# A change to a kernel

A Trainium2 kernel in raw Bass. Each change is traced through the code before it is run; then its result is given, and at the end why.

## The inputs

From the reference program:

~~~python
D_MODEL = 1024
BATCH = 1
SEQ = 512
DEPTH = 2
CHUNK = 64
HEAD_DIM = 64
N_HEADS = (D_MODEL // 2) // HEAD_DIM
N_KV_HEADS = N_HEADS // 4
Q_PER_KV = N_HEADS // N_KV_HEADS
ATTN_WIDTH = N_HEADS * HEAD_DIM
KV_WIDTH = N_KV_HEADS * HEAD_DIM
WINDOW = 128
WINDOW_CHUNKS = WINDOW // CHUNK
POOL_WINDOWS = (2, 4, 8, 16)
POOL_GROUPS = len(POOL_WINDOWS)
POOL_WIDTH = D_MODEL // 2
POOL_GROUP_DIM = POOL_WIDTH // POOL_GROUPS
D_FF = ((8 * D_MODEL // 3 + 255) // 256) * 256
IN_WIDTH = ATTN_WIDTH + 2 * KV_WIDTH + POOL_WIDTH + 2 * D_MODEL
ROPE_THETA = 10000.0
EPS = 1e-6
N_ADA = 9
kernel_name = "hybrid_swa_sink_pool_macaron_adaln"
_drawn_inputs = setup_inputs
def setup_inputs(seed: int = 0) -> dict:
    key = jax.random.key(seed)
    ks = jax.random.split(key, 20)
    f32 = jnp.float32
    def nrm(k, shape, scale):
        return jax.random.normal(k, shape, f32) * scale
    x = nrm(ks[0], (BATCH, SEQ, D_MODEL), 1.0)
    c = nrm(ks[1], (BATCH, D_MODEL), 1.0)
    start = jax.random.randint(ks[2], (BATCH, 1), 0, 64, dtype=jnp.int32) * CHUNK
    positions = start + jnp.arange(SEQ, dtype=jnp.int32)[None, :]
    return {
        "x": x,
        "c": c,
        "positions": positions,
        "w_ada": nrm(ks[3], (DEPTH, D_MODEL, N_ADA * D_MODEL), 0.5 * D_MODEL ** -0.5),
        "b_ada": nrm(ks[4], (DEPTH, N_ADA * D_MODEL), 0.02),
        "norm_g": 1.0 + nrm(ks[5], (DEPTH, 3, D_MODEL), 0.05),
        "w_ff1_up": nrm(ks[6], (DEPTH, D_MODEL, 2 * D_FF), D_MODEL ** -0.5),
        "w_ff1_down": nrm(ks[7], (DEPTH, D_FF, D_MODEL), D_FF ** -0.5),
        "w_in": nrm(ks[8], (DEPTH, D_MODEL, IN_WIDTH), D_MODEL ** -0.5),
        "q_norm_g": 1.0 + nrm(ks[9], (DEPTH, HEAD_DIM), 0.05),
        "k_norm_g": 1.0 + nrm(ks[10], (DEPTH, HEAD_DIM), 0.05),
        "sinks": nrm(ks[11], (DEPTH, N_HEADS), 0.5),
        "w_pool_grp": nrm(ks[12], (DEPTH, POOL_GROUPS, POOL_GROUP_DIM, POOL_GROUP_DIM), POOL_GROUP_DIM ** -0.5),
        "pool_scale": 1.0 + nrm(ks[13], (DEPTH, POOL_WIDTH), 0.1),
        "w_attn_o": nrm(ks[14], (DEPTH, ATTN_WIDTH, D_MODEL), ATTN_WIDTH ** -0.5),
        "w_pool_o": nrm(ks[15], (DEPTH, POOL_WIDTH, D_MODEL), POOL_WIDTH ** -0.5),
        "w_out": nrm(ks[16], (DEPTH, D_MODEL, D_MODEL), D_MODEL ** -0.5),
        "w_ff2_up": nrm(ks[17], (DEPTH, D_MODEL, 2 * D_FF), D_MODEL ** -0.5),
        "w_ff2_down": nrm(ks[18], (DEPTH, D_FF, D_MODEL), D_FF ** -0.5),
    }
def setup_inputs(seed=0):
    import zlib
    import numpy as np
    out = dict(_drawn_inputs(seed))
    spreads = {}
    factors = {'norm_g': 2.914, 'q_norm_g': 8.0, 'k_norm_g': 8.0, 'sinks': 8.0}
    for name, (base, spread) in spreads.items():
        noise = np.random.default_rng([zlib.crc32(name.encode()), seed]).standard_normal(out[name].shape)
        drawn = base * np.exp(spread * noise) if base else spread * noise
        out[name] = __import__('jax').numpy.asarray(drawn.astype(out[name].dtype))
    for name, factor in factors.items():
        out[name] = (out[name] * factor).astype(out[name].dtype)
    return out
~~~

## The kernel

This version passes the check below. Parts that the changes do not touch are left out, as marked.

~~~python
from contextlib import ExitStack
import numpy as np
import concourse.bass as bass
from concourse import mybir
F32 = mybir.dt.float32
F32R = mybir.dt.float32r
I32 = mybir.dt.int32
ALU = mybir.AluOpType
ACT = mybir.ActivationFunctionType
AX_X = mybir.AxisListType.X
P = 128
D = 1024
S = 512
DEPTH = 2
CHUNK = 64
N_CHUNKS = S // CHUNK
# ... lines 17 to 22 left out
D_FF = 2816
# ... lines 24 to 28 left out
HALF_FT = D_FF // P // 2
# ... lines 30 to 35 left out
STAGE_SLOTS, BANKS = 3, 5
STAGE_W = HALF_FT * 2 * P
HI_W = HALF_FT * P
AHEAD = 3
FF_TILES = 2 * HALF_FT + KT
FF_LOADS = FF_TILES // 2
T_K, T_V, T_P = 4, 5, 6
T_GA = T_P + len(POOL_WINDOWS)
T_GP = T_GA + KT
T_Y = T_GP + KT
T_OUT = T_Y + 2 * KT
MIX_TILES = T_OUT + KT
MIX_LOADS = ([(t, 2) for t in range(0, T_GA, 2)]
             + [(T_GA + 5 * j + t, k) for j in range(3) for t, k in ((0, 1), (1, 2), (3, 2))] + [(T_Y - 1, 1)]
             + [(t, 2) for t in range(T_Y, MIX_TILES, 2)])
assert all(a + k == b for (a, k), (b, _) in zip(MIX_LOADS, MIX_LOADS[1:]))
TILES = 4 * FF_TILES + MIX_TILES
LOADS = 4 * FF_LOADS + len(MIX_LOADS)
assert FF_TILES % BANKS == 0 and MIX_TILES % BANKS == 0
# ... lines 55 to 61 left out
FF_ADA = 3 * KT
MIX_ADA = 3 * 2 * KT
ADA_PIECES = 4 * FF_ADA + MIX_ADA
FF_GROUPS, MIX_GROUPS = 3, 6
ADA_GROUPS = 4 * FF_GROUPS + MIX_GROUPS
FF_STEPS = list(range(FF_ADA))
# ... lines 68 to 75 left out
U_STEPS = 2 * KT
FIRST = AHEAD
OUT_BANKS = 4
QK = (T_K, 0, 1, 2, 3)
ATT0 = T_P + 6
SOFT = 6 * N_CHUNKS
# ... lines 82 to 102 left out
def trunk(nc, x, c, positions, w_ada, b_ada, norm_g, w_ff1_up, w_ff1_down, w_in, q_norm_g, k_norm_g,
          sinks, w_pool_grp, pool_scale, w_attn_o, w_pool_o, w_out, w_ff2_up, w_ff2_down, consts, out):
    ctx = ExitStack()
    with ctx:
# ... lines 107 to 118 left out
        r_h = region(2 * HALF_FT * KB2)
# ... lines 120 to 123 left out
        stage = [at(f"stage{s}", [P, STAGE_W], F32, r_stage + s * STAGE_W * 4) for s in range(STAGE_SLOTS)]
        w_lo = [at(f"w_lo{s}", [P, STAGE_W], F32R, r_stage + s * STAGE_W * 4) for s in range(STAGE_SLOTS)]
# ... lines 126 to 131 left out
        h_hi = at("h_hi", [P, HALF_FT, S], F32R, r_h)
        h_lo = at("h_lo", [P, HALF_FT, S], F32R, r_h + HALF_FT * KB2)
        LO = HALF_FT - KT
        q_rot = at("q_rot", [P, N_CHUNKS, QPK, CHUNK], F32, r_h + KT * KB2)
        k_rot = at("k_rot", [P, N_KV, S], F32, r_h + (KT + QPK) * KB2)
        first_at = [r_h + s * D * 4 for s in range(HALF_FT)] + [r_u + (KT + 2 * s) * KB2 for s in range(4)] + [r_e]
# ... lines 138 to 141 left out
        prod = at("prod", [P, 2, S], F32, r_g + 2 * KB2)
# ... lines 143 to 209 left out
        hi_ready = sem("hi_ready")
        lo_ready = sem("lo_ready")
        tile_done = sem("tile_done")
        product_ready = sem("product_ready")
        silu_ready = sem("silu_ready")
        h_hi_ready = sem("h_hi_ready")
# ... lines 216 to 266 left out
        def tiles_before(l, i, half=0):
            return l * TILES + (0, 2 * FF_TILES, 2 * FF_TILES + MIX_TILES)[i] + half * FF_TILES
        def loads_before(l, i, half=0):
            per = (0, 2 * FF_LOADS, 2 * FF_LOADS + len(MIX_LOADS))
            return l * (LOADS // STAGE_SLOTS) + per[i] // STAGE_SLOTS + half * (FF_LOADS // STAGE_SLOTS)
        def x_before(l, i, half=0):
            return HX * (1 + l * 5 + (0, 2, 3)[i] + half)
        def adds_before(l, i, half=0):
            return (KT - 2) + l * 5 * (KT - 2) + (0, 2, 3)[i] * (KT - 2) + half * (KT - 2)
        def products_before(l, i, half):
            return l * 4 * HALF_FT + (0, 0, 2)[i] * HALF_FT + half * HALF_FT
        def pieces_before(l, i, half=0):
            return l * ADA_PIECES + (0, 2 * FF_ADA, 2 * FF_ADA + MIX_ADA)[i] + half * FF_ADA
        def groups_before(l, i, half=0):
            return l * ADA_GROUPS + (0, 2 * FF_GROUPS, 2 * FF_GROUPS + MIX_GROUPS)[i] + half * FF_GROUPS
        def sums_before(l, i, half=0):
# ... lines 283 to 286 left out
        def first_call(l, i, half=0):
# ... lines 288 to 292 left out
        def depth(kind, n):
            if kind == "ff":
                return KT if n < 2 * HALF_FT or n >= FF_TILES else HALF_FT
            return QPK if T_Y <= n < T_OUT else KT
        def slot_of(kind, n):
            if kind == "ff" or n >= MIX_TILES:
                if kind == "mix":
# ... lines 300 to 306 left out
        def stage_tile(t, kind, n):
            s, _, j = slot_of(kind, n)
            k = depth(kind, n)
            return t[s][:, 0:k * 2 * P].rearrange("p (k c) -> p k c", c=2 * P)[:, :, j * P:(j + 1) * P]
        def hi_tile(n, k):
            return w_hi[n % BANKS][:, 0:k * P].rearrange("p (k c) -> p k c", c=P)
# ... lines 313 to 316 left out
        def _(sp):
            def ff_half(l, i, half, up, down):
# ... lines 319 to 321 left out
                for n in range(FF_LOADS):
                    s = n % STAGE_SLOTS
                    dst = stage[s][:, :].rearrange("p (k c) -> p k c", c=2 * P)
                    sp.wait_ge(tile_done, tiles_before(l, i, half) + 2 * n - 5 + DONE)
                    if n < HALF_FT:
                        for j in range(2):
                            sp.dma_start(dst[:, 0:KT, j * P:(j + 1) * P],
                                         up_v[l, :, :, bass.ds((half * HALF_FT + n) * P + j * D_FF, P)]
                                         ).then_inc(loaded[s], LOADED // 2)
                    else:
                        m = 2 * (n - HALF_FT)
                        sp.dma_start(dst[:, :, :], down_v[l, :, bass.ds(half * HALF_FT, HALF_FT), m * P:(m + 2) * P]
                                     ).then_inc(loaded[s], LOADED)
                    while sent < FF_ADA and FF_STEPS[max(sent - 2, 0)] + 4 <= 2 * n:
                        ada_piece(l, i, half, sent)
                        sent += 1
                assert sent == FF_ADA
            def ada_piece(l, i, half, a):
                g, k = divmod(a, KT)
                src = w_ada.rearrange("l (k p) n -> l k p n", p=P)
                free = pieces_before(l, i, half) + a + 1
                first = V_ORDER[3 * i] * D
                if i < 2:
                    sp.wait_ge(ada_used, free)
                    sp.dma_start(ada_stage[a % 2][:, :], src[l, k, :, bass.ds(first + g * ADA_W + half * 3 * ADA_W, ADA_W)]
                                 ).then_inc(ada_in[a % 2], 16)
                    return
                def next_layer(column):
                    with sp.If(l < DEPTH - 1):
                        sp.wait_ge(ada_used, free)
                        sp.dma_start(ada_stage[a % 2][:, :], src[DEPTH - 1, k, :, column]).then_inc(ada_in[a % 2], 16)
                    with sp.Else():
                        sp.wait_ge(ada_used, free)
                        sp.sem_inc(ada_in[a % 2], 16)
                if g < 2:
                    with sp.If(half < 1):
                        sp.wait_ge(ada_used, free)
                        sp.dma_start(ada_stage[a % 2][:, :], src[l, k, :, first + g * ADA_W:first + (g + 1) * ADA_W]
                                     ).then_inc(ada_in[a % 2], 16)
                    with sp.Else():
                        next_layer(slice((g + 1) * ADA_W, (g + 2) * ADA_W))
                else:
                    next_layer(bass.ds(half * 3 * ADA_W, ADA_W))
            def mix(l):
# ... lines 366 to 370 left out
                for n, (t, k) in enumerate(MIX_LOADS):
                    s = n % STAGE_SLOTS
                    dst = stage[s][:, 0:KT * 2 * P].rearrange("p (k c) -> p k c", c=2 * P)
# ... lines 374 to 377 left out
                    sp.wait_ge(tile_done, tiles_before(l, 1) + last + DONE)
# ... lines 379 to 384 left out
                    elif t < T_Y:
                        col = {T_K: K_OFF}.get(t, P_OFF + (t - T_P) * P)
                        sp.dma_start(dst[:, :, 0:k * P], in_v[l, :, :, col:col + k * P]).then_inc(loaded[s], LOADED)
                    elif t < T_OUT:
                        m = (t - T_Y) // 2
# ... lines 390 to 400 left out
                    while sent < MIX_ADA and MIX_STEPS[max(sent - 2, 0)] + 3 <= t:
                        ada_piece(l, 1, 0, sent)
                        sent += 1
                while sent < MIX_ADA:
                    ada_piece(l, 1, 0, sent)
# ... lines 406 to 413 left out
            with sp.Fori(0, DEPTH) as l:
                with sp.Fori(0, 2) as half:
                    ff_half(l, 0, half, w_ff1_up, w_ff1_down)
                mix(l)
                with sp.Fori(0, 2) as half:
                    ff_half(l, 2, half, w_ff2_up, w_ff2_down)
            for s in range(2):
                sp.wait_ge(tile_done, DEPTH * TILES + 2 * s - 5 + DONE)
                sp.dma_start(stage[s][:, 0:KT * 2 * P].rearrange("p (k c) -> p k c", c=2 * P),
# ... lines 423 to 428 left out
            sp.wait_ge(stored, 16 * 2 * JT)
            for s in range(2):
                sp.wait_ge(loaded[s], LOADED * (DEPTH * LOADS // STAGE_SLOTS + 1))
        @block.gpsimd
        def _(pool):
            def low_part(kind, base, n):
                pool.wait_ge(hi_ready, base + n + 1)
                t = stage_tile(stage, kind, n)
                nc.gpsimd.tensor_tensor(stage_tile(w_lo, kind, n), t, hi_tile(n, depth(kind, n)),
                                        ALU.subtract).then_inc(lo_ready, 1)
            def window_sums(l, g):
                pool.wait_ge(mix_read, l * 26 + T_P + g + 1)
                if g:
                    pool.wait_ge(pool_mixed, (l * 4 + g) * 3)
                src = pool_in[g % 2]
                for i in range(g + 1):
                    step = 1 << i
                    done = l * 10 + g * (g + 1) // 2 + i
                    if i:
                        pool.wait_ge(pool_step, done)
                    nc.gpsimd.tensor_tensor(pool_s[i % 2][:, PAD:], src[:, PAD:], src[:, PAD - step:PAD + S - step],
                                            ALU.add).then_inc(pool_step, 1)
                    src = pool_s[i % 2]
            def u_low(l, i):
                for q in range(U_STEPS):
                    h, k = divmod(q, KT)
                    pool.wait_ge(u_hi_ready, (l * 3 + i) * U_STEPS + q + 1)
                    nc.gpsimd.tensor_tensor(u_lo[:, k, h * FH:(h + 1) * FH], u_f[:, q % 4, :],
                                            u_hi[:, k, h * FH:(h + 1) * FH], ALU.subtract).then_inc(u_lo_ready, 1)
            nc.gpsimd.memset(ones[:, :], 1.0).then_inc(pads_zeroed, 1)
            for n in range(1, AHEAD):
# ... lines 460 to 471 stand in the diff
                        pool.wait_ge(pads_zeroed, l * 4 + 5)
# ... lines 473 to 481 stand in the diff
                s, count, _ = slot_of(kind, n)
                act.wait_ge(loaded[s], LOADED * (loads + count))
                act.wait_ge(tile_done, tiles + n - BANKS + DONE)
                nc.scalar.activation(hi_tile(n, depth(kind, n)), stage_tile(stage, kind, n), ACT.Copy
                                     ).then_inc(hi_ready, 1)
            def square(x_count, m, adds):
                parts = [(m, slice(0, S))] if m < KT - 1 else [(m, slice(0, FH)), (m + 1, slice(FH, S))]
                for step, frames in parts:
                    act.wait_ge(x_updated, x_count + step + 1)
                    if 1 < m == step:
                        act.wait_ge(squares_added, adds + m - 1)
                    nc.scalar.activation((squares if m else sq_sum)[:, frames], x_t[:, m, frames], ACT.Square
                                         ).then_inc(squared, 1)
            def round_u(l, i):
                for q in range(U_STEPS):
                    h, k = divmod(q, KT)
                    act.wait_ge(u_f_ready, (l * 3 + i) * U_STEPS + q + 1)
                    nc.scalar.activation(u_hi[:, k, h * FH:(h + 1) * FH], u_f[:, q % 4, :], ACT.Copy
                                         ).then_inc(u_hi_ready, 1)
            def ff_half(l, i, half):
                tiles, loads = tiles_before(l, i, half), loads_before(l, i, half)
                for n in range(FF_TILES):
                    round_weights("ff", tiles, loads, n + AHEAD)
                    if n < 2 * HALF_FT and n % 2 == 0:
                        j = n // 2
                        act.wait_ge(tile_done, tiles + n + DONE)
                        if j >= 2:
# ... lines 509 to 514 stand in the diff
                if 1 <= a <= N_CHUNKS:
                    act.wait_ge(probs_turned, l * N_CHUNKS + a)
                    nc.scalar.activation(probs_t[:, :], ps6[:, :], ACT.Copy).then_inc(probs_kept, 1)
                if a < N_CHUNKS:
                    keys = slice(0, CHUNK) if a == 0 else slice(0, 2 * CHUNK)
                    act.wait_ge(soft_step, l * SOFT + soft_a(a))
                    for b in range(4):
                        nc.scalar.activation(probs[a % 2][:, b, keys], ps5[:, b * P:(b + 1) * P][:, keys], ACT.Exp,
                                             scale=HEAD ** -0.5, bias=neg_max[:, a % 2, b:b + 1],
                                             accum_out=e_sum[:, a % 2, b:b + 1]).then_inc(exp_ready, 1)
                    nc.scalar.activation(e_sink[:, a % 2, :], sink_d[:, a % 2, :], ACT.Exp).then_inc(exp_ready, 1)
            def mix(l):
                tiles, loads = tiles_before(l, 1), loads_before(l, 1)
                for n in range(MIX_TILES):
                    if not T_P <= n < T_Y:
                        round_weights("mix", tiles, loads, n + AHEAD)
                    if n == T_P:
                        for h in range(2):
                            act.wait_ge(v_turned, l * 2 + h + 1)
                            nc.scalar.activation(v_win[:, 4 * h:4 * h + 4, :].rearrange("p c d -> p (c d)"),
                                                 (ps6, ps7)[h][:, :], ACT.Copy).then_inc(v_kept, 1)
                    if n < 5:
                        act.wait_ge(mix_read, l * 26 + n + 1)
                        if n:
                            act.wait_ge(qk_summed, l * 5 + n)
                        nc.scalar.activation(squares[:, :], qk_raw[:, n, :], ACT.Square).then_inc(qk_squared, 1)
                    if T_GA <= n < T_Y:
                        g = n - T_GA
                        act.wait_ge(tile_done, tiles + n + DONE)
                        dst = gate_a[:, g, :] if g < KT else gate_p[g - KT][:, :]
                        if 3 <= g < KT:
                            act.wait_ge(rope_step, l * 15 + 15)
# ... lines 547 to 550 left out
                    if T_P <= n < T_Y:
                        round_weights("mix", tiles, loads, n + AHEAD)
# ... lines 553 to 583 left out
            for n in range(AHEAD):
                s, count, _ = slot_of("ff", n)
                act.wait_ge(loaded[s], LOADED * count)
                nc.scalar.activation(hi_tile(n, KT), stage_tile(stage, "ff", n), ACT.Copy).then_inc(hi_ready, 1)
            with act.Fori(0, DEPTH) as l:
                round_u(l, 0)
                with act.Fori(0, 2) as half:
                    ff_half(l, 0, half)
                round_u(l, 1)
                mix(l)
                round_u(l, 2)
                with act.Fori(0, 2) as half:
                    ff_half(l, 2, half)
            for t in range(1, 2 * JT, 2):
                h, j = divmod(t, JT)
                act.wait_ge(turned, KT + t + 1)
                nc.scalar.activation(out_rows[:, j, h * D // 2:(h + 1) * D // 2], bank[t % OUT_BANKS][:, :], ACT.Copy
                                     ).then_inc(turned_kept_act, 1)
        @block.vector
        def _(dve):
            def rsqrt_step(count, src, columns, over, step):
                v, y, t = nw_v[:, columns], nw_y[:, columns], nw_t[:, columns]
                if step:
                    dve.wait_ge(newton, count + step)
                if step == 0:
                    ins = nc.vector.tensor_scalar(v, src, 1.0 / over, EPS, ALU.mult, ALU.add)
                elif step == 1:
                    ins = nc.vector.tensor_scalar(y.bitcast(I32), v.bitcast(I32), 1, None, ALU.logical_shift_right)
                elif step == 2:
                    ins = nc.vector.tensor_scalar(y.bitcast(I32), y.bitcast(I32), -1.0, float(0x5F3759DF),
                                                  ALU.mult, ALU.add)
                elif step % 3 == 0:
                    ins = nc.vector.tensor_tensor(t, y, y, ALU.mult)
                elif step % 3 == 1:
                    ins = nc.vector.scalar_tensor_tensor(t, t, -0.5, v, ALU.mult, ALU.mult)
# ... lines 619 to 624 stand in the diff
                dve.wait_ge(ada_added, groups_before(l, i) + 1)
                both = shift_b[:, i, :, :].rearrange("p v k -> p (v k)")
                dve.wait_ge(vec_step, count)
                nc.vector.tensor_tensor(both, ada_sum[:, first:first + 2 * KT], lay[:, C_ADA + first:C_ADA + first + 2 * KT],
                                        ALU.add).then_inc(vec_step, 1)
                dve.wait_ge(vec_step, count + 1)
                nc.vector.scalar_tensor_tensor(scale[:, i, :], shift_b[:, i, 1, :], 1.0,
                                               lay[:, C_NORM + i * KT:C_NORM + (i + 1) * KT], ALU.add, ALU.mult
                                               ).then_inc(vec_step, 1)
                nc.vector.memset(ada_sum[:, first - KT:first + 2 * KT], 0.0).then_inc(vec_step, 1)
            def make_gate(l, i, half):
                at = 3 * i * KT
                count = 10 * l + (0, 4, 6)[i] + 2 * half
                dve.wait_ge(ada_added, groups_before(l, i) + 3)
                nc.vector.tensor_tensor(gate_v[:, :], ada_sum[:, at:at + KT], lay[:, C_ADA + at:C_ADA + at + KT], ALU.add
                                        ).then_inc(gate_step, 1)
                dve.wait_ge(gate_step, count + 1)
                nc.vector.tensor_scalar(gate[:, i, :], gate_v[:, :], 0.5, None, ALU.mult).then_inc(gate_step, 1)
                dve.wait_ge(gate_step, count + 2)
            def stats_step(call, sums, h, step):
                if step == 0:
                    dve.wait_ge(norm_summed, sums)
                rsqrt_step(newton_before(call), ps5[:, 2 * h:2 * h + 2], slice(2 * h, 2 * h + 2), D, step)
            def stats(call, sums, h):
                for step in range(NEWTON):
                    stats_step(call, sums, h, step)
            def normalise(l, i):
                base = (l * 3 + i) * U_STEPS
                def divide(q):
                    h, k = divmod(q, KT)
                    if k == 0:
                        dve.wait_ge(rstd_spread, (l * 3 + i) * 2 + h + 1)
                    if q >= 4:
                        dve.wait_ge(u_f_ready, base + q - 3)
# ... lines 659 to 661 left out
                def full(q):
                    h, k = divmod(q, KT)
                    dve.wait_ge(xn_ready, base + q + 1)
                    if q >= 4:
                        dve.wait_ge(u_lo_ready, base + q - 3)
# ... lines 667 to 681 left out
            def update_x(l, i, half, m, n, tiles):
# ... lines 683 to 686 left out
                if m < KT - 1:
                    dve.wait_ge(tile_done, tiles + n + DONE)
# ... lines 689 to 691 left out
                    return
                add_squares(x_count, m - 1, adds)
                dve.wait_ge(half_done, 5 * l + (0, 2, 3)[i] + half + 1)
                update(ps6, slice(0, FH))
                stats(first_call(l, i, half), sums_before(l, i, half) + 1, 0)
                dve.wait_ge(tile_done, tiles + n + DONE)
                update(bank[n % BANKS], slice(FH, S))
            def add_squares(x_count, m, adds):
                dve.wait_ge(squared, x_count + m + 1)
                if m >= 2:
                    dve.wait_ge(squares_added, adds + m - 1)
                nc.vector.tensor_tensor(sq_sum[:, :], sq_sum[:, :], squares[:, :], ALU.add).then_inc(squares_added, 1)
            def ada_piece(l, i, half, a):
                count, k = pieces_before(l, i, half), a % KT
                dve.wait_ge(ada_in[a % 2], 16 * (l * (ADA_PIECES // 2) + (0, FF_ADA, FF_ADA + MIX_ADA // 2)[i]
                                                 + half * (FF_ADA // 2) + a // 2 + 1))
                c_k = c_act[:, k:k + 1]
                if k == 0:
                    dve.wait_ge(ada_reduced, groups_before(l, i, half) + a // KT + 1)
                    nc.vector.tensor_scalar(ada_acc[:, :], ada_stage[a % 2][:, :], c_k, None, ALU.mult
                                            ).then_inc(ada_used, 1)
                else:
                    dve.wait_ge(ada_used, count + a + 2)
                    nc.vector.scalar_tensor_tensor(ada_acc[:, :], ada_stage[a % 2][:, :], c_k, ada_acc[:, :],
                                                   ALU.mult, ALU.add).then_inc(ada_used, 1)
            def ada_group(l, i, half, g):
                count = groups_before(l, i, half) + g
                dve.wait_ge(ada_reduced, count + 2)
                s = ada_sum[:, bass.ds(3 * i * KT + 4 * g + half * 12, 4)]
                nc.vector.tensor_tensor(s, s, ps7[:, 0:4], ALU.add).then_inc(ada_added, 1)
            def ff_half(l, i, half):
# ... lines 723 to 728 stand in the diff
                        dve.wait_ge(tile_done, tiles + n + DONE)
                        if j:
# ... lines 731 to 738 stand in the diff
                    if n >= 2 * HALF_FT:
                        update_x(l, i, half, n - 2 * HALF_FT, n, tiles)
                    if n and n % 8 == 0 and n // 8 <= FF_GROUPS:
# ... lines 742 to 748 stand in the diff
                nc.vector.tensor_copy(dst, bank[n % BANKS][:, :]).then_inc(mix_read, 1)
            def widen_rstd(l, i):
                if i:
                    dve.wait_ge(qk_spread, l * 5 + i)
                nc.vector.tensor_copy(rstd_b[:, :].rearrange("p (j c) -> p j c", c=HEAD),
                                      nw_y[:, 8 * QK[i]:8 * QK[i] + 8].unsqueeze(2).to_broadcast([P, 8, HEAD])
                                      ).then_inc(rstd_copied, 1)
            def norm_qk(l, i):
                dve.wait_ge(qk_spread, l * 5 + i + 1)
                g = C_KG if QK[i] == T_K else C_QG
                raw = qk_raw[:, QK[i], :]
                nc.vector.scalar_tensor_tensor(raw, ps6[:, :], lay[:, g:g + 1], raw, ALU.mult, ALU.mult
                                               ).then_inc(qk_normed, 1)
            def rope(l, i):
                count = l * 15 + 3 * i
                if i:
                    dve.wait_ge(rope_step, count)
                dve.wait_ge(qk_swapped, l * 5 + i + 1)
                nc.vector.tensor_tensor(rope_a[:, :], qk_raw[:, QK[i], :], cos_t[:, :], ALU.mult
                                        ).then_inc(rope_step, 1)
                nc.vector.tensor_tensor(rope_b[:, :], ps7[:, :], sin_t[:, :], ALU.mult).then_inc(rope_step, 1)
                dve.wait_ge(rope_step, count + 2)
                if QK[i] == T_K:
                    for g in range(N_KV):
                        r = slice(g * HEAD, (g + 1) * HEAD)
                        ins = nc.vector.tensor_tensor(k_rot[r, g, :], rope_a[r, :], rope_b[r, :], ALU.add)
                    ins.then_inc(rope_step, 1)
                else:
                    v = "p (c q) -> p c q"
                    nc.vector.tensor_tensor(q_rot[:, :, QK[i], :], rope_a[:, :].rearrange(v, q=CHUNK),
                                            rope_b[:, :].rearrange(v, q=CHUNK), ALU.add).then_inc(rope_step, 1)
            def pool_mix(l, g):
                dve.wait_ge(pool_step, l * 10 + (g + 1) * (g + 2) // 2)
                s, own, count = pool_s[g % 2], pool_in[g % 2], (l * 4 + g) * 3
                nc.vector.tensor_tensor(edge[:, :], s[:, PAD:2 * PAD], consts_s[:, K_CNT + g * PAD:K_CNT + (g + 1) * PAD],
                                        ALU.mult).then_inc(pool_mixed, 1)
                nc.vector.scalar_tensor_tensor(own[:, 2 * PAD:], s[:, 2 * PAD:], 1.0 / POOL_WINDOWS[g],
                                               own[:, 2 * PAD:], ALU.mult, ALU.subtract).then_inc(pool_mixed, 1)
                dve.wait_ge(pool_mixed, count + 2)
                nc.vector.tensor_tensor(own[:, PAD:2 * PAD], edge[:, :], own[:, PAD:2 * PAD], ALU.subtract
                                        ).then_inc(pool_mixed, 1)
            def pool_out(l, g):
                dve.wait_ge(pool_grouped, l * 4 + g + 1)
                count = (l * 4 + g) * 3
                nc.vector.tensor_scalar(pool_y[:, :], ps5[:, :], lay[:, C_POOL + g:C_POOL + g + 1], None, ALU.mult
                                        ).then_inc(pool_y_step, 1)
                dve.wait_ge(pool_y_step, count + 1)
                nc.vector.tensor_copy(h_hi[:, 4 + g, :], pool_y[:, :]).then_inc(pool_y_step, 1)
                dve.wait_ge(pool_y_step, count + 2)
                nc.vector.tensor_tensor(h_lo[:, LO + 4 + g, :], pool_y[:, :], h_hi[:, 4 + g, :], ALU.subtract
                                        ).then_inc(pool_y_step, 1)
            def attend(l, a):
                base = l * SOFT
                if a < N_CHUNKS:
                    keys = slice(0, CHUNK) if a == 0 else slice(0, 2 * CHUNK)
                    at_a = base + soft_a(a)
# ... lines 805 to 811 left out
                    nc.vector.tensor_tensor(sink_d[:, a % 2, :], neg_max[:, a % 2, :], neg_sink[:, :], ALU.subtract
                                            ).then_inc(soft_step, 1)
                if a >= 2:
                    ch = a - 2
                    dve.wait_ge(attended, l * N_CHUNKS + ch + 1)
                    count = (l * N_CHUNKS + ch) * 4
                    for g in range(N_KV):
                        r = slice(g * HEAD, (g + 1) * HEAD)
                        o = ps7[r, g * 256:(g + 1) * 256].rearrange("p (t q) -> p t q", q=CHUNK)
                        dst = h_hi[r, 0:QPK, ch * CHUNK:(ch + 1) * CHUNK]
                        nc.vector.tensor_copy(dst, o).then_inc(attn_step, 1)
                        dve.wait_ge(attn_step, count + 2 * g + 1)
                        nc.vector.tensor_tensor(h_lo[r, LO:LO + QPK, ch * CHUNK:(ch + 1) * CHUNK], o, dst, ALU.subtract
                                                ).then_inc(attn_step, 1)
                if a < N_CHUNKS:
                    dve.wait_ge(exp_ready, (l * N_CHUNKS + a + 1) * 5)
                    nc.vector.tensor_tensor(den[:, :], e_sum[:, a % 2, :], e_sink[:, a % 2, :], ALU.add
                                            ).then_inc(soft_step, 1)
                    dve.wait_ge(soft_step, at_a + 1)
                    nc.vector.reciprocal(inv_den[:, :], den[:, :]).then_inc(soft_step, 1)
                    dve.wait_ge(soft_step, at_a + 2)
                    p = probs[a % 2][:, :, keys]
                    w = CHUNK if a == 0 else 2 * CHUNK
                    nc.vector.tensor_tensor(p, p, inv_den[:, :].unsqueeze(2).to_broadcast([P, 4, w]), ALU.mult
                                            ).then_inc(soft_step, 1)
            def merged(l, n, tiles):
                m, which = divmod(n - T_Y, 2)
                count = (l * KT + m) * 4
                dve.wait_ge(tile_done, tiles + n + DONE)
                if which == 0:
                    if m == 0:
                        dve.wait_ge(gate_read, (l + 1) * 2 * KT)
                    else:
                        dve.wait_ge(merge_step, count)
                    nc.vector.scalar_tensor_tensor(merge[:, 0, :], gate_a[:, m, :], 1.0, bank[n % BANKS][:, :],
                                                   ALU.add, ALU.mult).then_inc(mix_read, 1)
                    return
                nc.vector.scalar_tensor_tensor(merge[:, 1, :], gate_p[m][:, :], 1.0, bank[n % BANKS][:, :],
                                               ALU.add, ALU.mult).then_inc(mix_read, 1)
                dve.wait_ge(mix_read, l * 26 + 10 + (n - T_Y) + 1)
                nc.vector.tensor_tensor(merge[:, 0, :], merge[:, 0, :], merge[:, 1, :], ALU.add).then_inc(merge_step, 2)
                dve.wait_ge(merge_step, count + 2)
                nc.vector.tensor_copy(u_hi[:, m, :], merge[:, 0, :]).then_inc(merge_step, 1)
                dve.wait_ge(merge_step, count + 3)
                nc.vector.tensor_tensor(u_lo[:, m, :], merge[:, 0, :], u_hi[:, m, :], ALU.subtract
                                        ).then_inc(merge_step, 1)
# ... lines 858 to 863 stand in the diff
                        rope(l, n - T_P - 1)
                        norm_qk(l, n - T_P)
                        if n - T_P + 1 < 5:
                            widen_rstd(l, n - T_P + 1)
                    if n in MIX_SUM_MIDDLE:
                        ada_group(l, 1, 0, MIX_SUM_MIDDLE[n])
                    if n == 0:
                        nc.vector.memset(k_rot[HEAD:, 0, :], 0.0)
                        nc.vector.memset(k_rot[0:HEAD, 1, :], 0.0)
                    if n == T_Y:
                        make_gate(l, 1, 0)
                    if n < 5:
                        read_tile(tiles, n, qk_raw[:, n, :])
                    if n == T_V:
                        read_tile(tiles, n, v_t[:, :])
                        ada_group(l, 1, 0, MIX_SUMS[n])
                        dve.wait_ge(qk_summed, (l + 1) * 5)
                        for step in range(NEWTON):
                            rsqrt_step(newton_before(CALLS * l + 5), ps5[:, 0:40], slice(0, 40), HEAD, step)
                        dve.wait_ge(newton, newton_before(CALLS * l + 6))
                        widen_rstd(l, 0)
                    if T_P <= n < T_P + 4:
                        if n == T_P:
                            dve.wait_ge(pads_zeroed, l * 4 + 5)
                        if n >= T_P + 2:
                            dve.wait_ge(pool_grouped, l * 4 + n - T_P - 1)
                        read_tile(tiles, n, pool_in[n % 2][:, PAD:])
                    if n == T_P:
                        norm_qk(l, 0)
                        widen_rstd(l, 1)
                    if n == T_P + 4:
                        rope(l, 4)
                    if T_P + 2 <= n <= T_P + 5:
                        pool_out(l, n - T_P - 2)
                    if n == ATT0:
                        dve.wait_ge(pool_grouped, (l + 1) * 4)
                        nc.vector.memset(probs[0][:, :, CHUNK:], 0.0).then_inc(probs_zeroed, 1)
                    if ATT0 <= n < ATT0 + N_CHUNKS + 2:
                        attend(l, n - ATT0)
                    if T_Y <= n < T_OUT:
# ... lines 904 to 909 stand in the diff
                        if step == n:
                            ada_piece(l, 1, 0, a)
            def angles():
                dve.wait_ge(late_in, N_LATE)
                nc.vector.tensor_copy(angle[:, :], pos_i[:, :]).then_inc(setup_step, 1)
                dve.wait_ge(setup_step, DEPTH + 1)
                nc.vector.tensor_scalar(angle[:, :], angle[:, :], consts_s[:, K_FREQ:K_FREQ + 1], None, ALU.mult
                                        ).then_inc(setup_step, 1)
                dve.wait_ge(setup_step, DEPTH + 2)
                nc.vector.tensor_scalar(turns[:, :], angle[:, :], float(1.0 / (2 * np.pi)), ROUND, ALU.mult, ALU.add
                                        ).then_inc(setup_step, 1)
                dve.wait_ge(setup_step, DEPTH + 3)
                nc.vector.tensor_scalar(turns[:, :], turns[:, :], ROUND, None, ALU.subtract).then_inc(setup_step, 1)
                for i, part in enumerate((TWO_PI_1, TWO_PI_2, TWO_PI_3)):
                    dve.wait_ge(setup_step, DEPTH + 4 + i)
                    nc.vector.scalar_tensor_tensor(angle[:, :], turns[:, :], -part, angle[:, :], ALU.mult, ALU.add
                                                   ).then_inc(setup_step, 1)
                dve.wait_ge(setup_step, DEPTH + 7)
                nc.vector.tensor_scalar(angle[:, :], angle[:, :], SIN_MAX, -SIN_MAX, ALU.min, ALU.max
                                        ).then_inc(setup_step, 1)
            dve.sem_inc(ada_used, 2)
            for l in range(DEPTH):
                dve.wait_ge(rows_turned, l + 1)
                nc.vector.tensor_copy(vec[:, l, :], (ps5, ps6)[l][:, 0:N_ROWS]).then_inc(setup_step, 1)
            for m in range(KT):
                dve.wait_ge(turned, m + 1)
                if m < KT - 1:
                    nc.vector.tensor_copy(x_t[:, m, :], bank[m % 4][:, :]).then_inc(x_updated, 1)
                else:
                    for h in range(2):
                        frames = slice(h * FH, (h + 1) * FH)
                        nc.vector.tensor_copy(x_t[:, m, frames], bank[m % 4][:, frames]).then_inc(x_updated, 1)
# ... lines 942 to 966 left out
            dve.wait_ge(hi_ready, 1)
            nc.vector.tensor_tensor(stage_tile(w_lo, "ff", 0), stage_tile(stage, "ff", 0), hi_tile(0, KT), ALU.subtract
                                    ).then_inc(lo_ready, 1)
            dve.wait_ge(first_reduced, 1)
            nc.vector.tensor_copy(ada_sum[:, (N_ADA - 2) * KT:], ps7[:, 0:2 * KT]).then_inc(ada_added, 1)
            with dve.Fori(0, DEPTH) as l:
# ... lines 973 to 976 left out
                with dve.Fori(0, 2) as half:
# ... lines 978 to 980 left out
                mix(l)
                vectors(l, 2)
                normalise(l, 2)
                with dve.Fori(0, 2) as half:
# ... lines 985 to 991 left out
        def _(pe):
            mm = nc.tensor.matmul
            def tile(kind, base, n, rhs_hi, rhs_lo, before=None, middle=None):
                k_n = depth(kind, n)
                hi, lo = hi_tile(n, k_n), stage_tile(w_lo, kind, n)
                pe.wait_ge(hi_ready, base + n + 1)
                pe.wait_ge(lo_ready, base + n + 1)
# ... lines 999 to 1009 left out
            def last_tile(kind, base, n, rhs_hi, rhs_lo, stats_of):
                k_n = depth(kind, n)
                hi, lo = hi_tile(n, k_n), stage_tile(w_lo, kind, n)
                pe.wait_ge(hi_ready, base + n + 1)
                pe.wait_ge(lo_ready, base + n + 1)
# ... lines 1015 to 1042 left out
            def first_tiles(l, i, kind, base, half_after):
                pe.wait_ge(x_updated, x_before(l, i) - 3)
                pe.wait_ge(hi_ready, base + FIRST)
                pe.wait_ge(lo_ready, base + FIRST)
                for h in range(2):
                    frames = slice(h * FH, (h + 1) * FH)
                    for k in range(KT):
                        step = (l * 3 + i) * U_STEPS + h * KT + k + 1
                        pe.wait_ge(u_hi_ready, step)
                        for n in range(FIRST):
                            hi, lo = hi_tile(n, KT), stage_tile(w_lo, kind, n)
# ... lines 1054 to 1056 left out
                        for n in range(FIRST):
                            last = mm(bank[n][:, frames], hi_tile(n, KT)[:, k, :], u_lo[:, k, frames], start=False,
# ... lines 1059 to 1063 left out
            def norm(l, i, kind):
                norm_spread(l, i, 0)
                norm_sum(x_before(l, i), adds_before(l, i), 1)
                first_tiles(l, i, kind, tiles_before(l, i), 3)
# ... lines 1068 to 1073 left out
            def ff_half(l, i, half):
                base = tiles_before(l, i, half)
                count = products_before(l, i, half)
                x_count = x_before(l, i, half)
                def one(n):
                    if n < BANKS:
                        pe.wait_ge(x_updated, x_count + n - BANKS + n // (BANKS - 1))
                    elif n - BANKS < 2 * HALF_FT:
                        pe.wait_ge(product_ready, count + (n - BANKS) // 2 + 1)
                    else:
                        pe.wait_ge(x_updated, x_count + n - BANKS - 2 * HALF_FT + 1)
                    if n < 2 * HALF_FT:
                        tile("ff", base, n, *u_parts())
                    elif n < FF_TILES - 1:
                        tile("ff", base, n, lambda k: h_hi[:, k, :], lambda k: h_lo[:, k, :],
                             before=(lambda k: pe.wait_ge(h_lo_ready, count + k + 1)) if n == 2 * HALF_FT else None)
                    else:
                        last_tile("ff", base, n, lambda k: h_hi[:, k, :], lambda k: h_lo[:, k, :],
# ... lines 1092 to 1097 left out
                for n in range(FIRST, FF_TILES):
# ... lines 1099 to 1164 left out
            def mix(l):
                base, x_count = tiles_before(l, 1), x_before(l, 1)
                for n in range(FIRST, MIX_TILES):
# ... lines 1168 to 1172 left out
                    elif o < T_Y:
                        pe.wait_ge(gate_read, l * 2 * KT + o - T_GA + 1)
                    elif o < T_OUT:
                        pe.wait_ge(mix_read, l * 26 + 10 + o - T_Y + 1)
                    else:
                        pe.wait_ge(x_updated, x_count + o - T_OUT + 1)
                    def middle(n=n):
# ... lines 1180 to 1183 left out
                        if n == T_P:
                            turn_v(l)
                        if T_P + 1 <= n <= T_P + 4:
                            swap_qk(l, n - T_P - 1)
                            spread_qk(l, n - T_P)
# ... lines 1189 to 1192 left out
                    if T_Y <= n < T_OUT:
                        part = 4 * ((n - T_Y) % 2)
                        if n == T_Y:
                            pe.wait_ge(attn_step, (l + 1) * N_CHUNKS * 4)
                        rhs = (lambda k, o=part: h_hi[:, o + k, :], lambda k, o=part: h_lo[:, LO + o + k, :])
# ... lines 1198 to 1201 left out
                    if n < MIX_TILES - 1:
                        tile("mix", base, n, *rhs, before=before, middle=middle)
                    else:
                        last_tile("mix", base, n, *rhs, (x_count + HX, adds_before(l, 1) + KT - 2))
# ... lines 1206 to 1209 left out
                    if n == T_P:
                        spread_qk(l, 0)
                    if T_P + 2 <= n <= T_P + 5:
                        group_pool(l, n - T_P - 2)
                    if n == T_P + 4:
# ... lines 1215 to 1247 left out
            with pe.Fori(0, DEPTH) as l:
                norm(l, 0, "ff")
                with pe.Fori(0, 2) as half:
                    ff_half(l, 0, half)
                norm(l, 1, "mix")
                mix(l)
                norm(l, 2, "ff")
                with pe.Fori(0, 2) as half:
# ... lines 1256 to 1270 left out
def kernel(**inputs):
# ... lines 1272 to 1276 left out
    args = [nc.dram_tensor(name, a.shape, mybir.dt.from_np(a.dtype), kind="ExternalInput").ap()
            for name, a in arrays.items()]
    out = nc.dram_tensor("out", (1, S, D), F32, kind="ExternalOutput").ap()
# ... lines 1280 to 1282 left out
~~~

## The check

Each version is built for the chip and then run in the instruction-level simulator with its race detector on. The run must end, and the outputs must be finite and agree with the reference within bounds. A version can fail by a data race, a semaphore race, a deadlock, NaN or inf, wrong values, a read of memory that it has not written, or a refusal by the build. The simulator fills memory that was never written with NaN and refuses most reads of bytes that still belong to an earlier tile.

## Change 1, to the kernel above

~~~diff
--- before.py
+++ after.py
@@ -460,12 +460,8 @@
                 low_part("ff", 0, n)
             with pool.Fori(0, DEPTH) as l:
                 u_low(l, 0)
-                with pool.Fori(0, 2) as half:
-                    for n in range(FF_TILES):
-                        low_part("ff", tiles_before(l, 0, half), n + AHEAD)
                 u_low(l, 1)
                 for n in range(MIX_TILES):
-                    low_part("mix", tiles_before(l, 1), n + AHEAD)
                     if n == 1:
                         for t in (*pool_in, *pool_s):
                             nc.gpsimd.memset(t[:, 0:PAD], 0.0).then_inc(pads_zeroed, 1)
@@ -473,9 +469,6 @@
                     if T_P - 1 <= n < T_P + 3:
                         window_sums(l, n - T_P + 1)
                 u_low(l, 2)
-                with pool.Fori(0, 2) as half:
-                    for n in range(FF_TILES):
-                        low_part("ff", tiles_before(l, 2, half), n + AHEAD)
         @block.scalar
         def _(act):
             def round_weights(kind, tiles, loads, n):
@@ -509,6 +502,10 @@
                             act.wait_ge(product_ready, products_before(l, i, half) + j - 1)
                         nc.scalar.activation(silu[:, j % 2, :], bank[n % BANKS][:, :], ACT.Silu
                                              ).then_inc(silu_ready, 1)
+                    if n < 2 * HALF_FT and n % 2 == 1:
+                        j = n // 2
+                        act.wait_ge(product_ready, products_before(l, i, half) + j + 1)
+                        nc.scalar.activation(h_hi[:, j, :], prod[:, j % 2, :], ACT.Copy).then_inc(h_hi_ready, 1)
                     if n >= 2 * HALF_FT:
                         square(x_before(l, i, half), n - 2 * HALF_FT, adds_before(l, i, half))
             def attend(l, a):
@@ -619,6 +616,11 @@
                 else:
                     ins = nc.vector.scalar_tensor_tensor(y, t, 1.5, y, ALU.add, ALU.mult)
                 ins.then_inc(newton, 1)
+            def low_part(kind, base, n):
+                dve.wait_ge(hi_ready, base + n + 1)
+                t = stage_tile(stage, kind, n)
+                nc.vector.tensor_tensor(stage_tile(w_lo, kind, n), t, hi_tile(n, depth(kind, n)),
+                                        ALU.subtract).then_inc(lo_ready, 1)
             def vectors(l, i):
                 count = l * VEC_STEPS + 2 + i * 3
                 first = (3 * i - 2) % N_ADA * KT
@@ -723,6 +725,7 @@
                 tiles = tiles_before(l, i, half)
                 count = products_before(l, i, half)
                 for n in range(FF_TILES):
+                    low_part("ff", tiles, n + AHEAD)
                     if n < 2 * HALF_FT and n % 2 == 1:
                         j = n // 2
                         dve.wait_ge(silu_ready, count + j + 1)
@@ -731,8 +734,8 @@
                             dve.wait_ge(h_lo_ready, count + j)
                         nc.vector.tensor_tensor(prod[:, j % 2, :], silu[:, j % 2, :], bank[n % BANKS][:, :], ALU.mult
                                                 ).then_inc(product_ready, 1)
-                        dve.wait_ge(product_ready, count + j + 1)
-                        nc.vector.tensor_copy(h_hi[:, j, :], prod[:, j % 2, :]).then_inc(h_hi_ready, 1)
+                        if n < FF_ADA:
+                            ada_piece(l, i, half, n)
                         dve.wait_ge(h_hi_ready, count + j + 1)
                         nc.vector.tensor_tensor(h_lo[:, j, :], prod[:, j % 2, :], h_hi[:, j, :], ALU.subtract
                                                 ).then_inc(h_lo_ready, 1)
@@ -742,7 +745,7 @@
                         ada_group(l, i, half, n // 8 - 1)
                     if n == 18:
                         make_gate(l, i, half)
-                    if n < FF_ADA:
+                    if n < FF_ADA and (n % 2 == 0 or n >= 2 * HALF_FT):
                         ada_piece(l, i, half, n)
             def read_tile(tiles, n, dst):
                 dve.wait_ge(tile_done, tiles + n + DONE)
@@ -858,6 +861,8 @@
             def mix(l):
                 tiles = tiles_before(l, 1)
                 for n in range(MIX_TILES):
+                    if not T_P <= n < T_Y:
+                        low_part("mix", tiles, n + AHEAD)
                     if T_P + 2 <= n <= T_P + 5:
                         pool_mix(l, n - T_P - 2)
                     if T_P + 1 <= n <= T_P + 4:
@@ -904,6 +909,8 @@
                         merged(l, n, tiles)
                     if n >= T_OUT:
                         update_x(l, 1, 0, n - T_OUT, n, tiles)
+                    if T_P <= n < T_Y:
+                        low_part("mix", tiles, n + AHEAD)
                     if n in MIX_SUMS and n != T_V:
                         ada_group(l, 1, 0, MIX_SUMS[n])
                     for a, step in enumerate(MIX_STEPS):
~~~

### Trace

1. The hunks in order.
   - Pool: three `low_part` loops are removed. This touches `w_lo`, `lo_ready` and `hi_ready`.
   - ACT `ff_half`: on odd n<22, `h_hi[:, j, :]` is copied from `prod` after `product_ready`, incrementing `h_hi_ready`.
   - DVE: a local `low_part` is defined.
   - DVE `ff_half`: `low_part("ff", tiles, n + AHEAD)` goes at the top of each step. The h_hi copy leaves, odd `ada_piece` moves into its place, and the final `ada_piece` condition changes.
   - DVE `mix`: `low_part("mix", …)` goes at the top of a step outside [T_P, T_Y), and after the step's reads, `attend` and `merged` inside it.

2. Constants: HALF_FT=11, KT=8, FF_TILES=30, T_P=6, T_GA=10, T_Y=26, T_OUT=42, MIX_TILES=50, ATT0=12, FF_ADA=24.

3. Tile coverage. Pool keeps tiles 1 and 2 and DVE keeps tile 0. The ff steps n=0..29 then make tiles 3..32, where 30..32 are the next phase's 0..2. The mix makes 3..52 with the two conditions complementary. Each tile is made once, in order. At the T_P edge, step 5 makes 8 at its top and step 6 makes 9 at its end. At T_Y, step 25 makes 28 and step 26 makes 29.

4. Operand legality. The subtraction reads `stage` F32 and `hi_tile` F32R and writes `w_lo` over the same stage bytes. The passing DVE code has exactly this instruction for tile 0. All operands start at partition 0, so the quadrant hang does not arise. An fp32 two-tensor operation runs at 1×, so the half-split of the 2-port modes, which would harm overlap, is absent. The ACT copy F32 to F32R in SBUF has the form of `round_weights`.

5. Can DVE's tile-3 increment stand in for Pool's 1 or 2 in `pe.wait_ge(lo_ready, base + FIRST)`? It is issued after `normalise(l, 0)`, whose `dve.wait_ge(u_lo_ready, base + q - 3)` rises only from Pool's `u_low`, queued behind tiles 1 and 2. The Trainium skill makes GpSimd FIFO per Q7 core, and completion needs all eight cores, so the later Pool completion implies the earlier ones. The count of three is met by the right three, and from tile 3 on only DVE increments.

6. Stage and w_hi reuse. SP load n waits `tiles + 2n - 5` in an ff half and `last` in the mix, so PE has finished the slot's tiles. PE waited for lo, and low waited for hi. ACT's rewrite of bank n%5 waits tile n-5, which likewise follows that tile's low read. Both orders survive the engine change.

7. h_hi and prod. DVE's product j waits `tile_done` of tile 2j+1 and increments `product_ready`. ACT waits count+j+1 and copies; DVE waits `h_hi_ready` count+j+1 before `h_lo`. For j=2, prod slot 0 was read by ACT for j=0, and DVE waited for that copy in step 1. For j=0 of the next half, slot 0 held j=10, equally waited for. PE's reads of the old h_hi finished before tile 1 of the new half, which the product waits for. PE waits `h_lo_ready`, which covers h_hi transitively. Later writes of `q_rot` over h_hi[8..10] come from DVE, which waited for ACT.

8. ff cycle test. At odd n=2j+1 ACT issues round n+3 before its new wait. DVE's top `low_part(n+3)` therefore gets its hi, then silu j (from ACT step n-1), then the product, which frees ACT. Trip n=1: round 4 needs load 2, which waits tile -1; low 4, product 0, piece 1, then h_hi. Trip n=21: round 24, low 24, product 10, piece 21. No circle.

9. Does a moved piece block? Piece n=2j+1 is sent after load j+2, which waits tile 2j-1. Its own `ada_used` wait is for piece n-2, used one odd step earlier. Pieces 0..20 even, 1..21 odd, then 22 and 23 at the tail each occur once and in order. `ada_group` at 8, 16 and 24 still follows pieces 7, 15 and 23. `ada_group` at step 8 waits a PE reduction with tiles through 11 already made low; where PE performs it is left out.

10. ff tail. Low 32 at n=29 needs ACT round 32, after ACT's square 6 in step 28. That square needs x update 6, done in DVE step 28. Round 32 needs tile 27 and, toward an ff half, load 1, which also waits tile 27. Neither needs DVE step 29. In the passing code ACT already rounds 32 before square 7, on which the last statistics depend.

11. mix tiles 5 to 11. Step 5 waits `qk_summed` 5 with low 8 already issued. Step 6 waits the first spread, which PE issues after tile 6. Step 7 needs swap 0 in the middle of tile 7, low since step 4. Step 8 needs `pool_grouped` 1, after tile 8, low since step 5; PE's group needs pool_mix at the top of step 8. Step 10 needs swap and spread at tile 10, low since step 7. Every wait concerns tile n, while low covers n+2.

12. Attention. `attend(a)` precedes low n+3, so it does not hold DVE away from the soft steps ACT awaits. ACT's exponentials do not need that low. PE's placement of the chunk work is left out; it only must come before tile n+3.

13. SP against mix pieces. After load t, pieces go whose a-2 satisfies MIX_STEPS+3<=t. Thus piece a-2 is used by DVE step t-3, whose low is of tile t, and load t is already issued. For the trailing `while sent < MIX_ADA`, low 50 at step 47 needs SP past that loop. A circle would need MIX_STEPS[45]>=47. Those constants are left out; but the last `ada_group` must run by step 49, ahead of that step's pieces, so piece 47 is at 48 or earlier. With one piece per step, piece 45 is then at 46 or earlier, whose low 49 is loaded by (48,2). Two pieces in a late step would be the risk.

14. Waits lost with the removed Pool blocks. The pad memsets formerly followed `hi_ready` of mix tile 4. Now they follow `u_low(l, 1)` alone. Do they race with ff readers if aliased? That last `u_hi_ready` follows ACT `round_u`, which follows DVE `normalise(l, 1)`. That follows `update_x` with `tile_done` of ff tile 29, so PE, ACT and DVE are past ff. For layer 1, DVE's and PE's pool work of layer 0 lies earlier still. `window_sums` keeps its own `mix_read` and `pool_mixed` waits. `u_low(l, 2)` writes `u_lo` only after `u_hi_ready` of that phase, which follows the last mix tile through `update_x`.

15. Weighing. Values are unchanged: same subtraction, same rounding to F32R on another engine. No race is found; the riskiest new access, ACT's h_hi write, closes at `act.wait_ge(product_ready, products_before(l, i, half) + j + 1)`. The remaining danger is a deadlock from DVE now standing in the weight pipeline, chiefly at mix step 47 or in unprinted PE placements. The printed lines favour a pass.

Verdict before the run: it passes the check (chance of passing: 80 in 100).

### Result

The version passed the check. It also gave the right result on a Trainium2 chip.

## Why change 1 passed

A near version deadlocked:

~~~text
DeadlockException: Deadlock detected!
simulate(): machine quiescent with 16 timeline(s) still parked — deadlock:
  Core 0: ACT waits for DVE, DVE waits for ACT.
  The program has branches, so an instruction said to be still to come may never run.
  Core 0: ACT is stuck at I-3386 (Activation, kernel.py:519): soft_step (Sem165) is 0 and must be >= 3. DVE I-5722 (TensorReduce, kernel.py:809) would add 1, but comes 4 instructions after I-5714, where DVE is stuck; 47 more instructions would add to it.
  Core 0: DVE is stuck at I-5714 (TensorTensor, kernel.py:622): hi_ready (Sem125) is 75 and must be >= 76. ACT I-2858 (Act
~~~

From that version to this one:

~~~diff
--- before.py
+++ after.py
@@ -862,5 +862,6 @@
                 tiles = tiles_before(l, 1)
                 for n in range(MIX_TILES):
-                    low_part("mix", tiles, n + AHEAD)
+                    if not T_P <= n < T_Y:
+                        low_part("mix", tiles, n + AHEAD)
                     if T_P + 2 <= n <= T_P + 5:
                         pool_mix(l, n - T_P - 2)
@@ -909,4 +910,6 @@
                     if n >= T_OUT:
                         update_x(l, 1, 0, n - T_OUT, n, tiles)
+                    if T_P <= n < T_Y:
+                        low_part("mix", tiles, n + AHEAD)
                     if n in MIX_SUMS and n != T_V:
                         ada_group(l, 1, 0, MIX_SUMS[n])
~~~

The weak point is the order of `low_part("mix", …)` and `attend` on DVE in mix. In steps 6 to 25, ACT's round of tile n+3 stands late in its step (`if T_P <= n < T_Y:`). At step 12 ACT first needs DVE's soft steps (`neg_max`, `sink_d`) for its exponentials: `act.wait_ge(soft_step, l * SOFT + soft_a(a))`. The line that keeps this right is the second `low_part`, placed after `attend` and `merged`, under `if T_P <= n < T_Y:`.

The near version called `low_part` at the top of every step. Its message fits step 12 of layer 0: base 60, tile 15, so DVE waits for `hi_ready` 60+15+1 = 76 and sees 75, tile 14 being rounded in step 11. ACT is parked at the Exp activation with `soft_step` 0 of 3. DVE's TensorReduce I-5722 would add to it, but comes after the parked I-5714. The message says that DVE waits for ACT, and ACT, which issues in order, is parked with `hi_ready` still at 75, so its round of tile 15 is queued behind that activation; the line calling ACT's `attend` is left out.

The deciding rule, from the code and the message: each engine issues in its own order, so a wait may not precede the instruction that the other engine needs before it can satisfy that wait. Outside steps 6 to 25 ACT rounds at the top, so DVE's early `low_part` matches.

The trace in hindsight. The forecast was right. Step 12 decided it: "`attend(a)` precedes low n+3", which is the order the near version lacked; it did not add that ACT's round of tile n+3 follows ACT's own `attend`, and step 15 ranked step 47 and unprinted PE placements instead. Step 12 rested on left-out PE lines; step 13 on the unprinted MIX_STEPS and on the guess "With one piece per step"; step 9 left the place of PE's reduction open. The run settles those doubts: no circle arises from the mix pieces, the reductions or the PE placements, in the simulator and on the chip.

To carry over. When work moves from a side engine onto one that trades results with the producer it must wait for, compare the two queues step by step: the new wait must come after every result which the producer needs before its own increment.
